# A change to a kernel

A Trainium2 kernel in Tile. Each change is traced through the code before it is run; then its result is given, and at the end why.

## The inputs

From the reference program:

~~~python
D_MODEL = 1024
BATCH = 1
SEQ = 512
DEPTH = 2
GRID_W = 64
CTX_LEN = 256
N_MIXERS = 2
N_ATTN_LAYERS = (DEPTH + N_MIXERS - 1) // N_MIXERS
N_RET_LAYERS = DEPTH // N_MIXERS
HEAD_DIM = 64
N_HEADS = D_MODEL // HEAD_DIM
N_KV_HEADS = N_HEADS // 4
GQA_GROUP = N_HEADS // N_KV_HEADS
WINDOW = 128
ATTN_BLOCK = 128
ATTN_PROJ = (N_HEADS + 2 * N_KV_HEADS) * HEAD_DIM
RET_HEADS = D_MODEL // 256
RET_QK_DIM = D_MODEL // RET_HEADS
RET_V_DIM = 2 * D_MODEL // RET_HEADS
RET_VWIDTH = 2 * D_MODEL
RET_CHUNK = 128
RET_PROJ = 2 * D_MODEL + 2 * RET_VWIDTH
D_FF = -(-8 * D_MODEL // (3 * 256)) * 256
ROPE_BASE = 10000.0
EPS = 1e-6
NEG_INF = -1e30
kernel_name = 'hybrid_swa_sink_retention_dit'
_drawn_inputs = setup_inputs
def setup_inputs(seed: int = 0) -> dict:
    key = jax.random.key(seed)
    ks = jax.random.split(key, 19)
    f32 = jnp.float32
    def nrm(k, shape, scale):
        return jax.random.normal(k, shape, f32) * scale
    gamma = 1.0 - 2.0 ** (-5.0 - np.arange(RET_HEADS))
    decay_init = jnp.asarray(np.log(gamma / (1.0 - gamma)), dtype=f32)
    return {
        'x': nrm(ks[0], (BATCH, SEQ, D_MODEL), 1.0),
        'c': nrm(ks[1], (BATCH, D_MODEL), 1.0),
        'ctx': nrm(ks[2], (BATCH, CTX_LEN, D_MODEL), 1.0),
        'c_ctx': nrm(ks[3], (D_MODEL,), 1.0),
        'ada_w': nrm(ks[4], (DEPTH, D_MODEL, 6 * D_MODEL), 0.5 * D_MODEL ** -0.5),
        'ada_b': nrm(ks[5], (DEPTH, 6 * D_MODEL), 0.02),
        'norm1_g': 1.0 + nrm(ks[6], (DEPTH, D_MODEL), 0.02),
        'norm2_g': 1.0 + nrm(ks[7], (DEPTH, D_MODEL), 0.02),
        'ffn_w_in': nrm(ks[8], (DEPTH, D_MODEL, 2 * D_FF), D_MODEL ** -0.5),
        'ffn_w_out': nrm(ks[9], (DEPTH, D_FF, D_MODEL), D_FF ** -0.5),
        'attn_w_qkv': nrm(ks[10], (N_ATTN_LAYERS, D_MODEL, ATTN_PROJ), D_MODEL ** -0.5),
        'attn_q_norm': 1.0 + nrm(ks[11], (N_ATTN_LAYERS, HEAD_DIM), 0.02),
        'attn_k_norm': 1.0 + nrm(ks[12], (N_ATTN_LAYERS, HEAD_DIM), 0.02),
        'attn_sink': nrm(ks[13], (N_ATTN_LAYERS, N_HEADS), 0.5),
        'attn_w_o': nrm(ks[14], (N_ATTN_LAYERS, N_HEADS * HEAD_DIM, D_MODEL), (N_HEADS * HEAD_DIM) ** -0.5),
        'ret_w_qkvg': nrm(ks[15], (N_RET_LAYERS, D_MODEL, RET_PROJ), D_MODEL ** -0.5),
        'ret_decay_logit': decay_init[None, None, :] + nrm(ks[16], (N_RET_LAYERS, 2, RET_HEADS), 0.01),
        'ret_gn_g': 1.0 + nrm(ks[17], (N_RET_LAYERS, RET_VWIDTH), 0.02),
        'ret_w_o': nrm(ks[18], (N_RET_LAYERS, RET_VWIDTH, D_MODEL), RET_VWIDTH ** -0.5),
    }
def setup_inputs(seed=0):
    import zlib
    import numpy as np
    out = dict(_drawn_inputs(seed))
    spreads = {}
    factors = {'norm1_g': 7.681,
     'norm2_g': 6.412,
     'attn_q_norm': 8.0,
     'attn_k_norm': 8.0,
     'attn_sink': 8.0,
     'ret_gn_g': 8.0}
    for name, (base, spread) in spreads.items():
        noise = np.random.default_rng([zlib.crc32(name.encode()), seed]).standard_normal(out[name].shape)
        drawn = base * np.exp(spread * noise) if base else spread * noise
        out[name] = jnp.asarray(drawn.astype(out[name].dtype))
    for name, factor in factors.items():
        out[name] = (out[name] * factor).astype(out[name].dtype)
    return out
~~~

## The kernel

This version passes the check below. Parts that the changes do not touch are left out, as marked.

~~~python
import math
from contextlib import ExitStack
import concourse.bass as bass
import concourse.tile as tile
from concourse import mybir
from concourse._compat import with_exitstack
F32 = mybir.dt.float32
F32R = mybir.dt.float32r
BF16 = mybir.dt.bfloat16
AF = mybir.ActivationFunctionType
ALU = mybir.AluOpType
P = 128
D = 1024
KT = D // P
SX = 512
SC = 256
HD = 64
NH = 16
NKV = 4
DFF = 2816
FT = DFF // P
FFN_GROUPS = (2, 4, 4, 4, 4, 4)
RH = 4
EPS = 1e-6
UNITS_AT = (16, 18, 20)
UNITS = (4, 5, 8)
SPLIT_AT = (2, 4)
HALVES = (slice(0, 256), slice(256, 512))
C_ADAB = 0
C_G = C_ADAB + 96
C_QG = C_G + 32
C_KG = C_QG + 1
C_SINK = C_KG + 1
C_DEC = C_SINK + 16
C_GN = C_DEC + 8
C_EPS = C_GN + 16
C_C = C_EPS + 1
N_SMALL = C_C + 16
NM = 7
PRB = 7
TTB = 6
ADA_RATE = 3.5
WO_C = "ppppvvvv"
SHIFT_AT = 3
@with_exitstack
def dit_kernel(ctx, tc, xT, cT, crow, small, consts, masks, tabs0, tabs1, jtab, adaQ, adaN, adaT, wst, out):
    nc = tc.nc
    mult, add, sub = ALU.mult, ALU.add, ALU.subtract
    PSUM = bass.MemoryType.PSUM
    NTOK = (SX, SC)
    cp = ctx.enter_context(tc.tile_pool(name="cp", bufs=1, reuse_waits="tile"))
    rp = ctx.enter_context(tc.tile_pool(name="rp", bufs=1, reuse_waits="tile"))
    psJ = ctx.enter_context(tc.tile_pool(name="psJ", bufs=1, reuse_waits="tile", space=PSUM))
    def T(pool, cols, tag, bufs, dt=F32):
        return pool.tile([P, cols], dt, tag=tag, bufs=bufs, name=tag)
    def pj(n=512):
        return T(psJ, 512, "pj", 2)[:, :n]
    sm_t = cp.tile([P, N_SMALL], F32, name="small_sb")
    cst = cp.tile([P, 256], F32, name="const_sb")
    nc.sync.dma_start(sm_t, small)
    ident, bd = cst[:, 0:128], cst[:, 128:256]
    ones = cp.tile([P, P], F32, name="ones_sb")
    nc.gpsimd.memset(ones, 1.0)
    eps = sm_t[:, C_EPS:C_EPS + 1]
    mods = {(l, s): cp.tile([P, 6, 8], F32, name=f"mod{l}{s}") for l in range(2) for s in range(2)}
    acol = {(l, s, w): cp.tile([P, 8], F32, name=f"acol{l}{s}{w}")
            for l, s, w in ((0, 0, 0), (0, 1, 0), (0, 0, 1), (0, 1, 1), (1, 0, 0), (1, 1, 0), (1, 0, 1))}
    gm2 = cp.tile([P, 32], F32, name="gm2")
    nc.vector.tensor_scalar(gm2, sm_t[:, C_G:C_G + 32], -2.0, None, op0=mult)
    qk_gain = cp.tile([P, 2], F32, name="qk_gain")
    nc.vector.tensor_scalar(qk_gain[:, 0:1], sm_t[:, C_QG:C_QG + 1], -0.25, None, op0=mult)
    nc.vector.tensor_scalar(qk_gain[:, 1:2], sm_t[:, C_KG:C_KG + 1], -2.0, None, op0=mult)
    nsink = cp.tile([P, NH], F32, name="nsink")
    nc.vector.tensor_scalar(nsink, sm_t[:, C_SINK:C_SINK + NH], -1.0, None, op0=mult)
    order = mybir.DependencyInfo(mybir.DependencyClass.NoSync, mybir.DependencyReason.DATA)
    turn = {"pre": None, "lnexp": [], "silu": []}
    def after(ins, others):
        for o in others:
            tc.add_manual_dep(ins.ins, o.ins.name, order, reason="table set turn")
    def ln_exp_turn():
        pre = nc.scalar.preload_act_table_set("natural_log_exp_and_others")
        after(pre, turn["silu"])
        turn.update(pre=pre, lnexp=[], silu=[])
    def lnexp(*args, **kw):
        ins = nc.scalar.activation(*args, **kw)
        after(ins, [turn["pre"]])
        turn["lnexp"].append(ins)
    def silu(out_, in_):
        ins = nc.scalar.activation(out_, in_, AF.Silu)
        after(ins, turn["silu"][:1] or turn["lnexp"])
        turn["silu"].append(ins)
    def fold_gain(l, s, which, d0=0, d1=8):
        g0 = (2 * l + which) * 8
        nc.vector.scalar_tensor_tensor(acol[l, s, which][:, d0:d1], mods[l, s][:, 3 * which + 1, d0:d1], 1.0,
                                       gm2[:, g0 + d0:g0 + d1], add, mult)
    wpos, wsel = [0], [0]
    def w_raw(pool=None, bufs=2):
        raw = T(pool or rp, 1024, "wraw", bufs)
        nc.sync.dma_start(raw, wst[wpos[0]])
        wpos[0] += 1
        return raw
    def w_parts(pool, own=2):
        bufs = own
        if wsel[0] % (2 + own) < 2:
            pool, bufs = rp, 2
        wsel[0] += 1
        return T(pool, 1024, "whi", bufs, F32R), T(pool, 1024, "wlo", bufs, F32R)
    def next_w(pool, own=2):
        raw = w_raw()
        hi, lo = w_parts(pool, own)
        nc.scalar.copy(hi, raw)
        nc.vector.tensor_tensor(lo, raw, hi, op=sub)
        return hi, lo
    def mm3(o, w, x, first, last):
        whi, wlo = w
        xhi, xlo = x
        nc.tensor.matmul(o, whi, xhi, start=first, stop=False)
        nc.tensor.matmul(o, wlo, xhi, start=False, stop=False)
        nc.tensor.matmul(o, whi, xlo, start=False, stop=last)
    def project(w, hs, o):
        for k in range(KT):
            mm3(o, (w[0][:, k * P:(k + 1) * P], w[1][:, k * P:(k + 1) * P]), hs[k], k == 0, k == KT - 1)
    def split(t, hi, lo):
        nc.scalar.copy(hi, t)
        return nc.vector.tensor_tensor(lo, t, hi, op=sub)
    def load_stream(s):
        res = []
        if s == 0:
            for k in range(KT):
                t = T(rp, 512, "res", 12)
                nc.sync.dma_start(t, xT[:, k, :])
                res.append(t)
        else:
            for k in range(0, KT, 2):
                t = T(rp, 512, "res", 12)
                nc.sync.dma_start(t.rearrange("p (a n) -> p a n", a=2), cT[:, k:k + 2, :])
                res += [t[:, 0:SC], t[:, SC:2 * SC]]
        return res
    def t_sq(n):
        return T(rp, 512, "sq", 2)[:, :n]
    def t_hn(n):
        return T(rp, 512, "hn", 2)[:, :n]
    def t_y(s):
        return T(rp, NTOK[s], f"y{s}", 1)
    def neg_half_rstd(y, z, tot, count):
        lnexp(y, tot, AF.Ln, scale=1.0 / count, bias=eps)
        lnexp(y, y, AF.Exp, scale=-0.5)
        nc.scalar.activation(z, y, AF.Square, scale=0.5 / math.sqrt(count))
        nc.vector.scalar_tensor_tensor(z, tot, count * EPS, z, add, mult)
        nc.vector.scalar_tensor_tensor(y, z, -0.75, y, add, mult)
    ssq = [None, None]
    def add_square(s, k, t, c=slice(None), eng=nc.vector, tmp=t_sq):
        if k == 0:
            if c.start in (None, 0):
                ssq[s] = t_y(s)
            return nc.scalar.activation(ssq[s][:, c], t[:, c], AF.Square)
        sq = tmp(NTOK[s])[:, c]
        ins = nc.scalar.activation(sq, t[:, c], AF.Square)
        eng.tensor_tensor(ssq[s][:, c], ssq[s][:, c], sq, op=add)
        return ins
    def rms(s, c=slice(None), bank=pj):
        y = ssq[s][:, c]
        n = y.shape[1]
        tot = bank()[:, :n]
        nc.tensor.matmul(tot, ones, y, start=True, stop=True)
        neg_half_rstd(y, t_sq(n), tot, D)
    def h_tiles(s):
        hi = T(rp, 512, "h", 24, F32R)
        if s == 0:
            return hi, T(rp, 512, "h", 24, F32R)
        return hi[:, 0:SC], hi[:, SC:2 * SC]
    def modulate(l, s, which, k, res, h, c=slice(None), t=None):
        y = ssq[s][:, c]
        if t is None:
            t = t_hn(y.shape[1])
        nc.vector.scalar_tensor_tensor(t, res[k][:, c], acol[l, s, which][:, k:k + 1], y, mult, mult)
        hi, lo = h[0][:, c], h[1][:, c]
        b = mods[l, s][:, 3 * which, k:k + 1]
        nc.scalar.activation(hi, t, AF.Identity, bias=b)
        return nc.vector.scalar_tensor_tensor(lo, t, b, hi, add, sub)
    def norm_mod(l, s, which, res):
        h = []
        for k in range(KT):
            h.append(h_tiles(s))
            last = modulate(l, s, which, k, res, h[k])
        return h, last
    def gated_add(s, l, part, d, o, res):
        nc.vector.scalar_tensor_tensor(res[d], o, mods[l, s][:, part, d:d + 1], res[d], mult, add)
    def cond_rows(pool):
        cr = pool.tile([P, 2048], F32, name="crow_sb")
        nc.sync.dma_start(cr, crow.broadcast_to([P, 2048]))
        for i in range(2):
            silu(cr[:, i * 1024:(i + 1) * 1024], cr[:, i * 1024:(i + 1) * 1024])
        return cr
    def ada_tile(l, part, d, streams, engines, cr, pool, bufs, behind=()):
        j = part * 8 + d
        w = T(pool, 1024, "adaw", bufs)
        nc.sync.dma_start(w, adaT[l, j])
        sums = []
        for s, e in zip(streams, engines):
            col = mods[l, s][:, part, d:d + 1]
            row = cr[:, s * 1024:(s + 1) * 1024]
            bias = sm_t[:, C_ADAB + l * 48 + j:C_ADAB + l * 48 + j + 1]
            if e == "v":
                junk = T(pool, 1024, "junk", 1, BF16)
                after(nc.vector.tensor_tensor_reduce(junk, w, row, 1.0, bias, mult, add, col), behind)
            else:
                nc.gpsimd.tensor_tensor(w, w, row, op=mult)
                def add_up(col=col, bias=bias):
                    ins = nc.scalar.activation(w, w, AF.Copy, accum_out=col)
                    nc.gpsimd.tensor_tensor(col, col, bias, op=add)
                    return ins
                sums.append(add_up)
        return sums
    A = ExitStack()
    psA = A.enter_context(tc.tile_pool(name="psA", bufs=1, reuse_waits="tile", space=PSUM))
    hp = A.enter_context(tc.tile_pool(name="hA", bufs=1, reuse_waits="tile"))
    pT = lambda: T(psA, 512, "pT", 2)
    pO = lambda: T(psA, 512, "pO", 1)
    nc.sync.dma_start(cst, consts)
    ccol = cp.tile([P, 8, 32], F32, name="ccol")
    nc.vector.memset(ccol, 0.0)
    silu(ccol[:, :, 0:2], sm_t[:, C_C:C_C + 16].rearrange("p (k s) -> p k s", s=2))
    ln_exp_turn()
    def ada_unit(u):
        part, d0 = u // 2, u % 2 * 4
        o = pj()[:, 0:P]
        for kk in range(4):
            w = T(rp, 1024, "wraw", 2)
            nc.sync.dma_start(w, adaN[u, kk])
            for a in range(2):
                for j in range(4):
# ... lines 233 to 236 left out
        nc.scalar.copy(rows, o)
        t = pj()[:, 0:P]
        nc.tensor.transpose(t, rows, ident)
        tv = t.rearrange("p (j c) -> p c j", c=32)
        for s in range(2):
            nc.vector.tensor_tensor(mods[0, s][:, part, d0:d0 + 4], tv[:, s, :],
                                    sm_t[:, C_ADAB + 4 * u:C_ADAB + 4 * u + 4], op=add)
    def ada_quarter_load(q):
        w = []
        for i in range(4):
            w.append(T(st_p, 1024, "adan", 8))
            nc.sync.dma_start(w[i], adaQ[q, i // 2, i % 2])
        return w
    def ada_quarter(q, w):
        o = pT()[:, 0:256]
        for part in range(2):
            for k2 in range(4):
                for j in range(4):
                    k = 2 * k2 + j // 2
                    c0 = (k % 4) * 256 + j % 2 * P
                    nc.tensor.matmul(o[32 * j:32 * j + 32, part * P:(part + 1) * P], ccol[:, k, :],
                                     w[2 * part + k // 4][:, c0:c0 + P], start=k2 == 0, stop=k2 == 3)
        rows = T(cp, 256, "rows", 2)
        nc.scalar.copy(rows, o)
        t = pT()[:, 0:256]
        for part in range(2):
            nc.tensor.transpose(t[:, part * P:(part + 1) * P], rows[:, part * P:(part + 1) * P], ident)
        tv = t.rearrange("p (f h d c) -> p c h f d", f=2, h=2, d=2)
        bias = sm_t[:, C_ADAB:C_ADAB + 16].rearrange("p (f d) -> p f d", f=2)[:, :, 2 * q:2 * q + 2]
        for s in range(2):
            col = mods[0, s][:, 0:2, 2 * q:2 * q + 2]
            nc.vector.tensor_tensor(col, tv[:, s, 0], bias, op=add)
            nc.vector.tensor_tensor(col, tv[:, s, 1], col, op=add)
            fold_gain(0, s, 0, 2 * q, 2 * q + 2)
    akv = A.enter_context(tc.tile_pool(name="akv", bufs=1, reuse_waits="tile"))
    psS = ExitStack()
    ps_v = psS.enter_context(tc.tile_pool(name="psS", bufs=1, reuse_waits="tile", space=PSUM))
    St = ExitStack()
    st_p = St.enter_context(tc.tile_pool(name="st", bufs=1, reuse_waits="tile"))
    h = [[], []]
    raw = []
    def load_w(pool, tag, bufs):
        raw.append(T(pool, 1024, tag, bufs))
        nc.sync.dma_start(raw[-1], wst[wpos[0]])
        wpos[0] += 1
    def split_w(pool):
        w = raw[len(wkv)]
        wkv.append((T(pool, 1024, "whi", 2, F32R), T(pool, 1024, "wlo", 2, F32R)))
        split(w, *wkv[-1])
    wkv = []
    res0 = [load_stream(0), None]
    wq = [ada_quarter_load(0)]
    load_w(rp, "wraw", 2)
    load_w(rp, "wraw", 2)
    load_w(st_p, "adan", 8)
    wq.append(ada_quarter_load(1))
    res0[1] = load_stream(1)
    load_w(st_p, "adan", 8)
    wq += [ada_quarter_load(2), ada_quarter_load(3)]
    rope0 = T(akv, 1024, "rope0", 1)
    nc.sync.dma_start(rope0.rearrange("p (a n) -> p a n", a=2), tabs0)
    mask = T(akv, NM * P, "mask", 1, BF16)
    mtmp = [t_hn(min(4, NM - i) * P) for i in range(0, NM, 4)]
    for i, mt in enumerate(mtmp):
        nc.sync.dma_start(mt, masks[:, 4 * i * P:4 * i * P + mt.shape[1]])
    kvx = [pj(), pj()]
    kvc = pO()
    kvv = [T(ps_v, 512, "kvv", 3) for _ in range(3)]
    def squares0(s):
        for k in range(KT):
            add_square(s, k, res0[s][k], tmp=(t_sq, lambda n: T(st_p, SC, "sc", 2)[:, :n])[s])
    def stats0(s):
        squares0(s)
        rms(s, bank=pT)
    def hidden0(s, *ks):
        y, ts = ssq[s], []
        for k in ks:
            h[s].append(h_tiles(s))
            ts.append(T(st_p, 512, "hs", 3)[:, :NTOK[s]])
            nc.vector.scalar_tensor_tensor(ts[-1], res0[s][k], acol[0, s, 0][:, k:k + 1], y, mult, mult)
            nc.scalar.activation(h[s][k][0], ts[-1], AF.Identity, bias=mods[0, s][:, 0, k:k + 1])
        for k, t in zip(ks, ts):
            nc.vector.scalar_tensor_tensor(h[s][k][1], t, mods[0, s][:, 0, k:k + 1], h[s][k][0], add, sub)
    def keys(s, q):
        for j in range(2):
            o = kvx[j] if s == 0 else kvc[:, j * SC:(j + 1) * SC]
            for k in (2 * q, 2 * q + 1):
                ws = slice(k * P, (k + 1) * P)
                (whi, wlo), (xhi, xlo) = wkv[j], h[s][k]
                for i, (a, b) in enumerate(((whi, xhi), (wlo, xhi), (whi, xlo))):
                    nc.tensor.matmul(o, a[:, ws], b, start=k + i == 0 and (s == 0 or j == 0),
                                     stop=k == KT - 1 and i == 2, skip_group_check=s == 1)
    def values(s, q):
        for t in ((0, 1, 2, 3), (4, 5))[s]:
            tok = slice((t - 4 * s) * P, (t - 4 * s) * P + P)
            o = kvv[t // 2][:, t % 2 * 256:t % 2 * 256 + 256]
            for k in (2 * q, 2 * q + 1):
                cs = slice((k % 4) * 256, (k % 4) * 256 + 256)
                (whi, wlo), (hi, lo) = wkv[2 + q // 2], h[s][k]
                for i, (a, b) in enumerate(((hi, whi), (hi, wlo), (lo, whi))):
                    nc.tensor.matmul(o, a[:, tok], b[:, cs], start=k + i == 0 and t % 2 == 0,
                                     stop=k == KT - 1 and i == 2, skip_group_check=True)
    with tc.manual_schedule(engines={mybir.EngineType.PE, mybir.EngineType.DVE, mybir.EngineType.Activation}):
# ... lines 340 to 350 left out
        rms(1, bank=pT)
# ... lines 352 to 374 left out
    ap = At.enter_context(tc.tile_pool(name="ap", bufs=1, reuse_waits="tile"))
# ... lines 376 to 382 left out
    def rope_key(t):
        yy = T(ap, 512, "tt", TTB)
        nc.vector.stream_shuffle(yy, t, swap16)
        nc.vector.tensor_tensor(t, t, rope0[:, 0:512], op=mult)
        nc.vector.tensor_tensor(yy, yy, rope0[:, 512:1024], op=mult)
        nc.vector.tensor_tensor(t, t, yy, op=add)
    def key_factor(i):
        tot = pT()
        nc.tensor.matmul(tot, bd, ksq[i], start=True, stop=True)
        y = T(ap, 641, "pr", PRB)[:, :512]
        neg_half_rstd(y, ksq[i], tot, HD)
        nc.vector.tensor_tensor(kn[i], kn[i], y, op=mult)
    def key_parts(e, src):
        k1, k2 = T(akv, 512, "k", 12, F32R), T(akv, 512, "k", 12, F32R)
        src = src[64 * e:64 * e + 64, :]
        nc.scalar.copy(k1[0:64, :], src)
        nc.scalar.copy(k2[64:128, :], src)
        hi_same = (k1[0:64, :], k2[64:128, :])[e]
        nc.vector.tensor_tensor(k1[64:128, :], src, hi_same, op=sub)
        nc.vector.tensor_tensor(k2[0:64, :], src, hi_same, op=sub)
        return k1, k2
    q, stats = {}, {}
    def make_q(j):
        w = next_w(ap, 1)
        qs = T(ap, 36, "qs", 4).rearrange("p (f n) -> p f n", f=3)
        sqs, o = [], [None, None]
        def part(s, k0, k1):
            if k0 == 0:
                o[s] = pj(NTOK[s])
            for k in range(k0, k1):
                mm3(o[s], (w[0][:, k * P:(k + 1) * P], w[1][:, k * P:(k + 1) * P]), h[s][k], k == 0, k == KT - 1)
# ... lines 414 to 450 left out
        def first():
            part(0, 0, 5)
        def second():
            part(0, 5, KT)
            shape(0)
            part(1, 0, 3)
        def third():
            part(1, 3, KT)
            shape(1)
# ... lines 460 to 462 left out
    with tc.manual_schedule(engines={mybir.EngineType.PE}):
# ... lines 464 to 485 left out
    psA2 = At.enter_context(tc.tile_pool(name="psA2", bufs=1, reuse_waits="tile", space=PSUM))
# ... lines 487 to 490 left out
    class Block:
        def __init__(self, g, s, b):
            self.g, self.s, self.b = g, s, b
            self.lk = list(range(max(0, b - 1), min(4, b + 2))) if s == 0 else []
            ck = [4, 5]
            self.keys = ck + self.lk if s == 0 and b == 3 else self.lk + ck
            self.pr = []
        def score(self, i):
# ... lines 499 to 533 left out
            for e in range(2):
                pt = self.pr[i - 1 + e]
                nc.gpsimd.tensor_scalar(pt[:, :n], pt[:, :n], st[:, 6 + e:7 + e], 1.0, op0=mult, op1=mult)
            if i == 3:
                self.tt = []
        def turn(self, ki):
            if ki >= len(self.keys):
                return
            tp = pT()
            for a in range(4):
                nc.tensor.transpose(tp[:, a * P:(a + 1) * P], self.pr[(0, 2, 1, 3)[a]][:, ki * P:(ki + 1) * P], ident)
            tt = T(ap, 512, "tt", TTB)
            self.last = nc.scalar.copy(tt, tp) if ki % 2 == 0 else nc.vector.tensor_copy(tt, tp)
            self.tt.append(tt)
        def output(self):
            g, s, b = self.g, self.s, self.b
            O = pO()[:, :256]
            for ki, (t, tt) in enumerate(zip(self.keys, self.tt)):
                vg = vt[t][:, g * HD:(g + 1) * HD]
                f, l = ki == 0, ki == len(self.keys) - 1
                for e in range(2):
                    ins = nc.tensor.matmul(O[64 * e:64 * e + 64, :], vg, tt[:, 256 * e:256 * e + 256], start=f, stop=l)
                    if f:
                        tc.add_manual_dep(ins.ins, self.last.ins.name, run_dep, reason="value products in one run")
# ... lines 558 to 566 left out
            if b % 2 == 0:
                o_raw[g, s, b // 2] = T(rp, 512, "res", 12)
            dst = o_raw[g, s, b // 2].rearrange("p (e b q) -> p e b q", e=2, b=2)[:, :, b % 2, :]
            nc.vector.tensor_copy(dst, O.rearrange("p (e q) -> p e q", e=2))
    def attend(g, s, b):
        blk = Block(g, s, b)
        for i in range(4):
            blk.score(i)
        for ki in range(len(blk.keys)):
            blk.turn(ki)
        blk.output()
    def split_o(g):
        for e in range(2):
            hi, lo = T(rp, 512, "h", 24, F32R), T(rp, 512, "h", 24, F32R)
            for bp in range(2):
                cs = slice(bp * 256, bp * 256 + 256)
                split(o_raw[g, 0, bp][:, e * 256:e * 256 + 256], hi[:, cs], lo[:, cs])
            o_t[0][2 * g + e] = (hi, lo)
            oc = T(rp, 512, "h", 24, F32R)
            split(o_raw[g, 1, 0][:, e * 256:e * 256 + 256], oc[:, 0:SC], oc[:, SC:])
            o_t[1][2 * g + e] = (oc[:, 0:SC], oc[:, SC:])
# ... lines 588 to 591 left out
    for e in range(2):
        kx[2 + e] = key_parts(e, kn[2])
    dec = sm_t[:, C_DEC:C_DEC + 8]
    lg = cp.tile([P, 8], F32, name="lg")
    t1 = cp.tile([P, 8], F32, name="lg_t1")
    t2 = cp.tile([P, 8], F32, name="lg_t2")
    t3 = cp.tile([P, 8], F32, name="lg_t3")
# ... lines 599 to 604 left out
    NTERM = 10
# ... lines 606 to 611 left out
    dcol = cp.tile([P, 4, RH], F32, name="dcol")
# ... lines 613 to 616 left out
    for g in range(NKV):
        for i, (s, b) in enumerate(((0, 0), (0, 1), (0, 2), (0, 3), (1, 0), (1, 1))):
            attend(g, s, b)
            if g < NKV - 1 and i in (1, 3):
                for piece in make_q(2 * g + 2 + i // 3):
                    piece()
            if 6 * g + i in UNITS_AT:
                ada_unit(UNITS[UNITS_AT.index(6 * g + i)])
            if (g, i) == SPLIT_AT:
                split_o(0)
                split_o(1)
        if g == 2:
            split_o(2)
    xr = load_stream(0)
    cres = load_stream(1)
    At.close()
    wo_p = A.enter_context(tc.tile_pool(name="wo", bufs=1, reuse_waits="tile"))
    cr = cond_rows(wo_p)
    wsel[0] = 0
    sums = []
    for d4 in range(0, KT, 4):
        w = [next_w(wo_p) for _ in range(4)]
        for s, res in ((0, xr), (1, cres)):
            for d in range(d4, d4 + 4):
                o = pj(NTOK[s])
                project(w[d - d4], o_t[s], o)
                gated_add(s, 0, 2, d, o, res)
                ins = add_square(s, d, res[d], eng=(nc.vector, nc.gpsimd)[s])
                for add_up in sums[:2]:
                    after(add_up(), [ins])
                del sums[:2]
                if s == 0:
                    for part in ((3,), (4, 3))[d // 4]:
                        sums += ada_tile(0, part, d, (0, 1), ("v", WO_C[d]), cr, wo_p, 4)
                if s == 1 and d == 4:
                    ln_exp_turn()
                    rms(0)
    assert not sums
    rms(1)
    A.close()
    def ffn(l, streams, hs, halves, extra, done, ahead=(), hm=None):
        F = ExitStack()
        psF = F.enter_context(tc.tile_pool(name="psF", bufs=1, reuse_waits="tile", space=PSUM))
        fp = F.enter_context(tc.tile_pool(name="fp", bufs=1, reuse_waits="tile"))
        count = [0]
        own = 4 if hm else 2
        sA = []
        def sums():
            q1, q2 = HALVES
            shift = mods[l, 0][:, 3]
            sh2 = T(fp, 8, "sh2", 1)
            nc.vector.tensor_tensor(sh2[:, 0:4], shift[:, 0:4], shift[:, 4:8], op=add)
            for k in range(4):
                t1, t2 = hm[k], hm[k + 4]
                nc.vector.scalar_tensor_tensor(t2[:, q2], t1[:, q2], sh2[:, k:k + 1], t2[:, q2], add, add)
                nc.vector.tensor_tensor(t1[:, q2], t1[:, q1], t1[:, q2], op=sub)
                nc.vector.scalar_tensor_tensor(t1[:, q1], t2[:, q2], shift[:, k:k + 1], t1[:, q1], sub, sub)
                nc.vector.scalar_tensor_tensor(t2[:, q1], t2[:, q1], shift[:, k + 4:k + 5], t1[:, q1], add, sub)
                for t in (t2, t1):
                    sA.append((T(fp, 512, "sA", 16, F32R), T(fp, 512, "sA", 16, F32R)))
                    split(t, *sA[-1])
        def operand_a(n):
            if isinstance(n, int):
                return lambda k: [a[:, HALVES[n % 2 if n < 3 else n == 3]] for a in sA[2 * k + (n in (2, 3))]]
            c, k0 = HALVES[n[0] == "2"], 4 * (n[1] == "2")
            return lambda k: [a[:, c] for a in hs[0][k0 + k]]
        def hidden_seven(act):
            g, u = w_raw(fp, 2), w_raw()
            b = {"11": w_parts(fp, own)}
            b["22"] = T(rp, 512, "h", 24, F32R), T(rp, 512, "h", 24, F32R)
            b["14"], b["32"] = w_parts(fp, own), w_parts(fp, own)
            l_, r_ = slice(0, 512), slice(512, 1024)
            split(g, *b["11"])
            nc.vector.tensor_tensor(g[:, l_], u[:, l_], g[:, l_], op=sub)
            split(u[:, r_], *b["22"])
            nc.vector.tensor_tensor(u[:, l_], u[:, r_], u[:, l_], op=sub)
            nc.vector.tensor_tensor(u[:, r_], u[:, r_], g[:, l_], op=sub)
            nc.vector.tensor_tensor(g[:, r_], g[:, r_], u[:, r_], op=sub)
            split(u, *b["32"])
            split(g, *b["14"])
            def product(o, a, n, c0, first):
                x = operand_a(a)
                for k in range(4):
                    ws = slice(c0 + k * P, c0 + (k + 1) * P)
                    (whi, wlo), (xhi, xlo) = (a[:, ws] for a in b[n]), x(k)
                    for i, (p, r) in enumerate(((whi, xhi), (wlo, xhi), (whi, xlo))):
                        nc.tensor.matmul(o, p, r, start=first and k + i == 0, stop=k == 3 and i == 2,
                                         skip_group_check=not first)
            X, Y, Z = (T(psF, 512, n, 2)[:, 0:SC] for n in "XYZ")
            t, up = t_hn(SX), t_sq(SX)
            e1, e2 = T(rp, 512, "res", 12), T(rp, 512, "res", 12)
            p1, z1, u2, u3 = e1[:, HALVES[0]], e1[:, HALVES[1]], e2[:, HALVES[0]], e2[:, HALVES[1]]
            product(Y, "11", "11", 0, True)
            nc.scalar.copy(p1, Y)
            product(Z, 1, "14", 0, True)
            nc.scalar.copy(z1, Z)
            product(Y, 2, "32", 512, False)
            nc.scalar.copy(u2, Y)
            product(X, "12", "11", 512, True)
            nc.vector.tensor_tensor(t[:, HALVES[0]], p1, X, op=add)
            silu(t[:, HALVES[0]], t[:, HALVES[0]])
            product(Y, 3, "32", 0, False)
            nc.scalar.copy(u3, Y)
            product(Z, 4, "22", 0, False)
            nc.vector.tensor_tensor(up[:, HALVES[0]], u2, Z, op=add)
            product(Y, "22", "14", 512, False)
            nc.vector.tensor_tensor(up[:, HALVES[1]], u3, z1, op=add)
            silu(t[:, HALVES[1]], Y)
            nc.vector.tensor_tensor(t, t, up, op=mult)
            hi, lo = T(fp, 512, "ax", 11, F32R), T(fp, 512, "ax", 11, F32R)
            split(t, hi, lo)
            act[0].append((hi, lo))
            count[0] += 1
        def hidden(act, first):
            if hm and count[0] >= 2:
                return hidden_seven(act)
            if hm and count[0] == 1:
                sums()
            w = ahead.pop(0) if ahead else [next_w(fp, own), next_w(fp, own)]
            if count[0] == SHIFT_AT:
                wsel[0] += 2
            for s, _ in streams:
                n = NTOK[s]
                if s == 0:
                    gu = None if hm else T(psF, 1024, "gu", 2)
                    hi, lo = T(fp, 512, "ax", 11, F32R), T(fp, 512, "ax", 11, F32R)
                else:
                    gu = T(psF, 512, "guc", 2)
                    hl = T(fp, 512, "ac", 6, F32R)
                    hi, lo = hl[:, 0:SC], hl[:, SC:]
                go, uo = (gu[:, 0:n], gu[:, n:2 * n]) if gu else (T(psF, 512, "X", 2), T(psF, 512, "Y", 2))
                for c in HALVES if count[0] < halves else (slice(0, n),):
                    hc = [(a[:, c], b[:, c]) for a, b in hs[s]]
                    project(w[0], hc, go[:, c])
                    project(w[1], hc, uo[:, c])
                t = (t_hn, t_sq)[s](n)
                silu(t, go)
                nc.vector.tensor_tensor(t, t, uo, op=mult)
                last = split(t, hi, lo)
                act[s].append((hi, lo))
            extra(count[0], first, fp, [last])
            count[0] += 1
        def output(act, gsz, final):
            nd = 1024 // (gsz * P)
            w = []
            def one(s, res, d):
                while len(w) * nd <= d:
                    w.append(next_w(fp, own))
                wd = w[d // nd]
                o = pj(NTOK[s])
                for k in range(gsz):
                    c0 = k * nd * P + (d % nd) * P
                    mm3(o, (wd[0][:, c0:c0 + P], wd[1][:, c0:c0 + P]), act[s][k], k == 0, k == gsz - 1)
                gated_add(s, l, 5, d, o, res)
                if final:
                    done(s, d, res[d])
            if final:
                for s, res in streams:
                    for d in range(KT):
                        one(s, res, d)
            else:
                for d in range(KT):
                    for s, res in streams:
                        one(s, res, d)
        prev = None
        for gsz in FFN_GROUPS:
            act = {s: [] for s, _ in streams}
            for f in range(gsz):
                hidden(act, f == 0)
                if f == 0 and prev is not None:
                    output(*prev, False)
            prev = (act, gsz)
        output(*prev, True)
        F.close()
    gate2 = [(0, 5, d, (0, 1)) for d in range(KT)]
    ada_q = [(1, part, d, (0, 1)) for part in (0, 1) for d in range(KT)]
    ada_q += [(1, part, d, (0,)) for part in (2, 3, 4, 5) for d in range(KT)]
    cr_f, ada_n = [None], [0]
    def ada_step(i, first, pool, behind):
        if i == 0:
            cr_f[0] = cond_rows(pool)
        for _ in range((2, 4, 2)[i] if i < 3 else 0):
            ada_tile(*gate2.pop(0), ("v", "v"), cr_f[0], pool, 2, behind)
        while not first and ada_q and ada_n[0] < ADA_RATE * (i - 2):
            l, part, d, ss = ada_q.pop(0)
            ada_n[0] += len(ss)
            ada_tile(l, part, d, ss, ("v",) * len(ss), cr_f[0], pool, 2, behind)
    def square_and_stats(s, d, t):
        add_square(s, d, t, eng=(nc.vector, nc.gpsimd)[s])
        if s == 1 and d == 1:
            ln_exp_turn()
            rms(0)
        if s == 1 and d == KT - 1:
            rms(1)
    for s in range(2):
        fold_gain(0, s, 1)
    hx, _ = norm_mod(0, 0, 1, xr)
    hc, _ = norm_mod(0, 1, 1, cres)
    ffn(0, ((0, xr), (1, cres)), (hx, hc), 0, ada_step, square_and_stats)
    for l, s, w in ((1, 0, 0), (1, 1, 0), (1, 0, 1)):
        fold_gain(l, s, w)
    wsel[0] = 0
    wq = [next_w(None), next_w(None)]
    R = ExitStack()
    psR = R.enter_context(tc.tile_pool(name="psR", bufs=1, reuse_waits="tile", space=PSUM))
    qp = R.enter_context(tc.tile_pool(name="qp", bufs=1, reuse_waits="tile"))
    pv = lambda: T(psR, 512, "pv", 2)
    h = [norm_mod(1, 0, 0, xr)[0], norm_mod(1, 1, 0, cres)[0]]
    rope1 = T(qp, 1024, "rope1", 1)
    nc.sync.dma_start(rope1.rearrange("p (a n) -> p a n", a=2), tabs1)
    cos1, sin1 = rope1[:, 0:512], rope1[:, 512:1024]
    jt = T(qp, 1152, "jt", 1)
    nc.sync.dma_start(jt, jtab)
    def rope_pair(o, tag):
        res = []
        for op, f0, f1 in ((sub, cos1, sin1), (add, sin1, cos1)):
            a, b = t_hn(SX), t_sq(SX)
            nc.vector.tensor_tensor(a, o[0], f0, op=mult)
            nc.vector.tensor_tensor(b, o[1], f1, op=mult)
            nc.gpsimd.tensor_tensor(a, a, b, op=op)
            hi, lo = T(qp, 512, tag, 4, F32R), T(qp, 512, tag, 4, F32R)
            split(a, hi, lo)
            res.append((hi, lo))
        return res
    def strips(hd):
        lf, lb = lg[:, hd:hd + 1], lg[:, 4 + hd:5 + hd]
        nlb = dcol[:, 3, hd:hd + 1]
        dx, dcx, dt_ = T(qp, 896, "dx", 1), T(qp, 640, "dcx", 1), T(qp, 640, "dt", 1)
        lnexp(dx[:, 512:896], jt[:, 128:512], AF.Exp, scale=lf)
        lnexp(dx[:, 0:384], jt[:, 0:384], AF.Exp, scale=nlb, bias=dcol[:, 2, hd:hd + 1])
        lnexp(dt_[:, 0:128], jt[:, 640:768], AF.Exp, scale=lf)
        lnexp(dt_[:, 128:256], jt[:, 768:896], AF.Exp, scale=lb)
        nc.vector.tensor_tensor(dt_[:, 0:256], dt_[:, 0:256], jt[:, 896:1152], op=mult)
        nc.vector.tensor_tensor(dx[:, 384:512], dt_[:, 0:128], dt_[:, 128:256], op=add)
        lnexp(dcx, jt[:, 0:640], AF.Exp, scale=lf, bias=dcol[:, 0, hd:hd + 1])
        lnexp(dt_, jt[:, 0:640], AF.Exp, scale=nlb, bias=dcol[:, 1, hd:hd + 1])
        nc.vector.tensor_tensor(dcx, dcx, dt_, op=add)
        return dx, dcx
    dx, dcx = strips(0)
    for hd in range(RH):
        o = []
        for i in range(2):
            w = wq[i] if hd == 0 else next_w(qp)
            oo = pj()
            project(w, h[0], oo)
            o.append(oo)
        qh = rope_pair(o, "rq")
        wk = [next_w(qp), next_w(qp)]
        o = []
        for i in range(2):
            oo = pv()
            project(wk[i], h[0], oo)
            o.append(oo)
        kh = rope_pair(o, "rk")
        kch = []
        for i in range(2):
            oo = pj()[:, :SC]
            project(wk[i], h[1], oo)
            kk = T(qp, 512, "rkc", 2, F32R)
            split(oo, kk[:, 0:SC], kk[:, SC:])
            kch.append((kk[:, 0:SC], kk[:, SC:]))
        wv = [next_w(qp) for _ in range(4)]
        acc = [T(psR, 1024, "acc", 2), T(psR, 1024, "acc", 2)]
        ov = [acc[n // 2][:, (n % 2) * 512:(n % 2) * 512 + 512] for n in range(4)]
        def scores(m):
            s = 0 if m < 4 else 1
            mm = m - 4 * s
            tok = slice(mm * P, mm * P + P)
            vo = pv()
            for k in range(KT):
                wk_ = wv[k // 2]
# ... lines 888 to 891 left out
                nc.tensor.matmul(vo, lo[:, tok], wk_[0][:, cs], start=False, stop=k == KT - 1)
            vhi, vlo = T(rp, 512, "res", 12, F32R), T(rp, 512, "res", 12, F32R)
            split(vo, vhi, vlo)
            so = pj()
            kk = kh if s == 0 else kch
            for i in range(2):
                khi, klo = kk[i]
# ... lines 899 to 901 left out
                nc.tensor.matmul(so, klo[:, tok], qhi, start=False, stop=i == 1)
            sd = T(qp, 512, "sd", 1)
            dec_ap = dx[:, 384 - 128 * mm:896 - 128 * mm] if s == 0 else dcx[:, 128 - 128 * mm:640 - 128 * mm]
            nc.vector.scalar_tensor_tensor(sd, so, 1.0 / 16.0, dec_ap, mult, mult)
            shi, slo = T(qp, 512, "ss", 4, F32R), T(qp, 512, "ss", 4, F32R)
            split(sd, shi, slo)
            return (vhi, vlo), (shi, slo)
        def accumulate(m, v, sc):
            for n in range(4):
                ns = slice(n * P, n * P + P)
                nc.tensor.matmul(ov[n], sc[0][:, ns], v[0], start=m == 0, stop=False)
                nc.tensor.matmul(ov[n], sc[0][:, ns], v[1], start=False, stop=False)
                nc.tensor.matmul(ov[n], sc[1][:, ns], v[0], start=False, stop=m == 5)
        pend = None
        for m in range(6):
            cur = scores(m)
            if pend is not None:
                accumulate(m - 1, *pend)
            pend = cur
        accumulate(5, *pend)
        if hd:
            ln_exp_turn()
        yn = []
        mv = T(qp, 24, "mv", 1)
        mean, var = mv[:, 0:8:2], mv[:, 1:8:2]
        r, z = mv[:, 8:12], mv[:, 12:16]
        for n in range(4):
            bst = T(qp, 8, "bst", 4)
            nc.vector.bn_stats(bst[:, 0:6], ov[n])
            nc.vector.bn_aggr(mv[:, 2 * n:2 * n + 2], bst[:, 0:6])
        lnexp(r, var, AF.Ln, bias=eps)
        lnexp(r, r, AF.Exp, scale=-0.5)
        nc.vector.tensor_tensor(z, r, r, op=mult)
# ... lines 935 to 937 left out
        for n in range(4):
            yt_ = T(qp, 512, "yn", 4)
            nc.vector.tensor_scalar(yt_, ov[n], mv[:, 2 * n:2 * n + 1], r[:, n:n + 1], op0=sub, op1=mult)
            yn.append(yt_)
        if hd < RH - 1:
            dx, dcx = strips(hd + 1)
        yt = []
        for e in range(4):
            w = next_w(qp)
            go = pj()
            project(w, h[0], go)
            sg = T(qp, 512, "sg", 2)
            silu(sg, go)
            tp = pv()
            for n in range(4):
                nc.tensor.transpose(tp[:, n * P:(n + 1) * P], yn[n][:, e * P:(e + 1) * P], ident)
            j = C_GN + hd * 4 + e
            nc.vector.scalar_tensor_tensor(sg, tp, sm_t[:, j:j + 1], sg, mult, mult)
            hi, lo = T(qp, 512, "yt", 8, F32R), T(qp, 512, "yt", 8, F32R)
            split(sg, hi, lo)
            yt.append((hi, lo))
        w = []
        def out_tile(d, c):
            while len(w) * 2 <= d:
                w.append(next_w(qp))
            oo = pv()[:, c]
            for k in range(4):
                c0 = k * 256 + (d % 2) * P
                mm3(oo, (w[d // 2][0][:, c0:c0 + P], w[d // 2][1][:, c0:c0 + P]),
                    (yt[k][0][:, c], yt[k][1][:, c]), k == 0, k == 3)
            nc.vector.scalar_tensor_tensor(xr[d][:, c], oo, mods[1, 0][:, 2, d:d + 1], xr[d][:, c], mult, add)
# ... lines 969 to 972 left out
        hx = [h_tiles(0) for _ in range(KT)]
        hm = [T(rp, 512, "h", 24) for _ in range(KT)]
# ... lines 975 to 983 left out
        ahead = [[next_w(None), next_w(None)]]
# ... lines 985 to 989 left out
def _cols(w, n0, n):
    return w[:, n0:n0 + n].reshape(KT, P, n).transpose(1, 0, 2).reshape(P, KT * n)
def _weight_stream(np, qkv, wo0, ffn_in, ffn_out, qkvg, wo1):
# ... lines 993 to 997 left out
    def q_tile(j):
        ch.append(_cols(qkv, 128 * j, 128))
# ... lines 1000 to 1004 left out
    for d in range(KT):
        ch.append(_cols(wo0, 128 * d, 128))
    def ffn(w_in, w_out):
        def output(f0, gsz):
            nd = 1024 // (gsz * P)
            rows = w_out[f0 * P:(f0 + gsz) * P].reshape(gsz, P, D).transpose(1, 0, 2)
            for i in range(D // (nd * P)):
                ch.append(rows[:, :, i * nd * P:(i + 1) * nd * P].reshape(P, 1024))
        f0, prev = 0, None
        for gsz in FFN_GROUPS:
            for f in range(f0, f0 + gsz):
                ch.append(_cols(w_in, 128 * f, 128))
                ch.append(_cols(w_in, DFF + 128 * f, 128))
                if f == f0 and prev is not None:
                    output(*prev)
            prev = (f0, gsz)
            f0 += gsz
        output(*prev)
    ffn(ffn_in[0], ffn_out[0])
    perm = np.concatenate([np.arange(0, 64), np.arange(128, 192), np.arange(64, 128), np.arange(192, 256)])
    for hd in range(RH):
# ... lines 1026 to 1037 left out
def _angles(np, head_dim):
    ax = head_dim // 2
    inv = (np.float32(10000.0) ** (-np.arange(0, ax, 2, dtype=np.float32) / np.float32(ax))).astype(np.float32)
    pos = np.arange(SX)
    ar = ((pos // 64).astype(np.float32)[:, None] * inv).astype(np.float64)
    ac = ((pos % 64).astype(np.float32)[:, None] * inv).astype(np.float64)
    f = np.float32
    return np.cos(ar).astype(f), np.sin(ar).astype(f), np.cos(ac).astype(f), np.sin(ac).astype(f)
# ... lines 1046 to 1058 left out
    cr, sr, cc, sc = _angles(np, 64)
# ... lines 1060 to 1062 left out
    cr, sr, cc, sc = _angles(np, 256)
# ... lines 1064 to 1096 left out
def kernel(**inputs):
# ... lines 1098 to 1103 left out
    for name, a in arrs.items():
        arrays[f"in_{name}_dram"] = a
        args.append(nc.dram_tensor(f"in_{name}_dram", a.shape, mybir.dt.from_np(a.dtype),
                                   kind="ExternalInput").ap())
    args.append(nc.dram_tensor("out_0_dram", (P, KT, SX), F32, kind="ExternalOutput").ap())
# ... lines 1109 to 1114 left out
~~~

## The check

Each version is built for the chip and then run in the instruction-level simulator with its race detector on. The run must end, and the outputs must be finite and agree with the reference within bounds. A version can fail by a data race, a semaphore race, a deadlock, NaN or inf, wrong values, a read of memory that it has not written, or a refusal by the build. The simulator fills memory that was never written with NaN and refuses most reads of bytes that still belong to an earlier tile. Tile gives a tile its slot at its first write; tiles of one tag take their slots in the order in which the code first writes them, while other ready work may be reordered; a deadlock over slots is found when the kernel is built. The race detector takes semaphore waits and drains, with what follows from them, as order. Queue order serves between TensorE's matmuls and transposes, except in the row-tile case below; on another engine it does not order a compute instruction's write after an earlier compute instruction's read, whatever the distance. It also counts as data races, when nothing orders them, two engines on one PSUM bank and 32-partition quadrant, reads included; two matmuls from different row tiles of one tiling mode into one bank and quadrant; and two Pool instructions in which different Q7 cores both read or both write the same 16 partitions, the cores being counted from each operand's start partition. A wait on an engine's compute instruction covers its earlier compute instructions. Most reads of SBUF or PSUM bytes last written under another tensor's name are refused, padding included.

## Change 1, to the kernel above

~~~diff
--- before.py
+++ after.py
@@ -22,8 +22,8 @@
 FFN_GROUPS = (2, 4, 4, 4, 4, 4)
 RH = 4
 EPS = 1e-6
-UNITS_AT = (16, 18, 20)
-UNITS = (4, 5, 8)
+UNITS_AT = (14, 16, 18, 20)
+UNITS = (4, 5, 8, 6)
 SPLIT_AT = (2, 4)
 HALVES = (slice(0, 256), slice(256, 512))
 C_ADAB = 0
@@ -40,7 +40,6 @@
 PRB = 7
 TTB = 6
 ADA_RATE = 3.5
-WO_C = "ppppvvvv"
 SHIFT_AT = 3
 @with_exitstack
 def dit_kernel(ctx, tc, xT, cT, crow, small, consts, masks, tabs0, tabs1, jtab, adaQ, adaN, adaT, wst, out):
@@ -120,6 +119,12 @@
     def project(w, hs, o):
         for k in range(KT):
             mm3(o, (w[0][:, k * P:(k + 1) * P], w[1][:, k * P:(k + 1) * P]), hs[k], k == 0, k == KT - 1)
+    def project_pair(ws, hs, os, between=None):
+        for k in range(KT):
+            for w, o in zip(ws, os):
+                mm3(o, (w[0][:, k * P:(k + 1) * P], w[1][:, k * P:(k + 1) * P]), hs[k], k == 0, k == KT - 1)
+            if k == 2 and between:
+                between()
     def split(t, hi, lo):
         nc.scalar.copy(hi, t)
         return nc.vector.tensor_tensor(lo, t, hi, op=sub)
@@ -192,26 +197,15 @@
         for i in range(2):
             silu(cr[:, i * 1024:(i + 1) * 1024], cr[:, i * 1024:(i + 1) * 1024])
         return cr
-    def ada_tile(l, part, d, streams, engines, cr, pool, bufs, behind=()):
+    def ada_tile(l, part, d, streams, cr, pool, bufs, behind=()):
         j = part * 8 + d
         w = T(pool, 1024, "adaw", bufs)
         nc.sync.dma_start(w, adaT[l, j])
-        sums = []
-        for s, e in zip(streams, engines):
-            col = mods[l, s][:, part, d:d + 1]
-            row = cr[:, s * 1024:(s + 1) * 1024]
-            bias = sm_t[:, C_ADAB + l * 48 + j:C_ADAB + l * 48 + j + 1]
-            if e == "v":
-                junk = T(pool, 1024, "junk", 1, BF16)
-                after(nc.vector.tensor_tensor_reduce(junk, w, row, 1.0, bias, mult, add, col), behind)
-            else:
-                nc.gpsimd.tensor_tensor(w, w, row, op=mult)
-                def add_up(col=col, bias=bias):
-                    ins = nc.scalar.activation(w, w, AF.Copy, accum_out=col)
-                    nc.gpsimd.tensor_tensor(col, col, bias, op=add)
-                    return ins
-                sums.append(add_up)
-        return sums
+        for s in streams:
+            junk = T(pool, 1024, "junk", 1, BF16)
+            after(nc.vector.tensor_tensor_reduce(junk, w, cr[:, s * 1024:(s + 1) * 1024], 1.0,
+                                                 sm_t[:, C_ADAB + l * 48 + j:C_ADAB + l * 48 + j + 1], mult, add,
+                                                 mods[l, s][:, part, d:d + 1]), behind)
     A = ExitStack()
     psA = A.enter_context(tc.tile_pool(name="psA", bufs=1, reuse_waits="tile", space=PSUM))
     hp = A.enter_context(tc.tile_pool(name="hA", bufs=1, reuse_waits="tile"))
@@ -633,7 +627,7 @@
     wo_p = A.enter_context(tc.tile_pool(name="wo", bufs=1, reuse_waits="tile"))
     cr = cond_rows(wo_p)
     wsel[0] = 0
-    sums = []
+    ada_wo = [(part, d) for part in (3, 4) for d in range(4, KT)]
     for d4 in range(0, KT, 4):
         w = [next_w(wo_p) for _ in range(4)]
         for s, res in ((0, xr), (1, cres)):
@@ -641,20 +635,15 @@
                 o = pj(NTOK[s])
                 project(w[d - d4], o_t[s], o)
                 gated_add(s, 0, 2, d, o, res)
-                ins = add_square(s, d, res[d], eng=(nc.vector, nc.gpsimd)[s])
-                for add_up in sums[:2]:
-                    after(add_up(), [ins])
-                del sums[:2]
-                if s == 0:
-                    for part in ((3,), (4, 3))[d // 4]:
-                        sums += ada_tile(0, part, d, (0, 1), ("v", WO_C[d]), cr, wo_p, 4)
+                add_square(s, d, res[d])
+                if ada_wo and (s or d < 4):
+                    ada_tile(0, *ada_wo.pop(0), (0, 1), cr, wo_p, 4)
                 if s == 1 and d == 4:
                     ln_exp_turn()
                     rms(0)
-    assert not sums
-    rms(1)
+    assert not ada_wo
     A.close()
-    def ffn(l, streams, hs, halves, extra, done, ahead=(), hm=None):
+    def ffn(l, streams, hs, halves, extra, done, ahead=(), hm=None, between=None):
         F = ExitStack()
         psF = F.enter_context(tc.tile_pool(name="psF", bufs=1, reuse_waits="tile", space=PSUM))
         fp = F.enter_context(tc.tile_pool(name="fp", bufs=1, reuse_waits="tile"))
@@ -728,11 +717,11 @@
             act[0].append((hi, lo))
             count[0] += 1
         def hidden(act, first):
-            if hm and count[0] >= 2:
+            if hm and count[0] >= 3:
                 return hidden_seven(act)
-            if hm and count[0] == 1:
+            w = ahead.pop(0) if ahead else [next_w(fp, own), next_w(fp, own)]
+            if hm and count[0] == 2:
                 sums()
-            w = ahead.pop(0) if ahead else [next_w(fp, own), next_w(fp, own)]
             if count[0] == SHIFT_AT:
                 wsel[0] += 2
             for s, _ in streams:
@@ -747,8 +736,11 @@
                 go, uo = (gu[:, 0:n], gu[:, n:2 * n]) if gu else (T(psF, 512, "X", 2), T(psF, 512, "Y", 2))
                 for c in HALVES if count[0] < halves else (slice(0, n),):
                     hc = [(a[:, c], b[:, c]) for a, b in hs[s]]
-                    project(w[0], hc, go[:, c])
-                    project(w[1], hc, uo[:, c])
+                    if count[0] < max(halves, 1) and s == 0:
+                        project_pair(w, hc, (go[:, c], uo[:, c]), between if count[0] == 0 else None)
+                    else:
+                        project(w[0], hc, go[:, c])
+                        project(w[1], hc, uo[:, c])
                 t = (t_hn, t_sq)[s](n)
                 silu(t, go)
                 nc.vector.tensor_tensor(t, t, uo, op=mult)
@@ -796,23 +788,24 @@
         if i == 0:
             cr_f[0] = cond_rows(pool)
         for _ in range((2, 4, 2)[i] if i < 3 else 0):
-            ada_tile(*gate2.pop(0), ("v", "v"), cr_f[0], pool, 2, behind)
+            ada_tile(*gate2.pop(0), cr_f[0], pool, 2, behind)
         while not first and ada_q and ada_n[0] < ADA_RATE * (i - 2):
             l, part, d, ss = ada_q.pop(0)
             ada_n[0] += len(ss)
-            ada_tile(l, part, d, ss, ("v",) * len(ss), cr_f[0], pool, 2, behind)
+            ada_tile(l, part, d, ss, cr_f[0], pool, 2, behind)
     def square_and_stats(s, d, t):
         add_square(s, d, t, eng=(nc.vector, nc.gpsimd)[s])
         if s == 1 and d == 1:
             ln_exp_turn()
             rms(0)
-        if s == 1 and d == KT - 1:
-            rms(1)
     for s in range(2):
         fold_gain(0, s, 1)
     hx, _ = norm_mod(0, 0, 1, xr)
-    hc, _ = norm_mod(0, 1, 1, cres)
-    ffn(0, ((0, xr), (1, cres)), (hx, hc), 0, ada_step, square_and_stats)
+    hc = []
+    def context_norm(l, which, to):
+        rms(1)
+        to += norm_mod(l, 1, which, cres)[0]
+    ffn(0, ((0, xr), (1, cres)), (hx, hc), 0, ada_step, square_and_stats, between=lambda: context_norm(0, 1, hc))
     for l, s, w in ((1, 0, 0), (1, 1, 0), (1, 0, 1)):
         fold_gain(l, s, w)
     wsel[0] = 0
@@ -821,7 +814,7 @@
     psR = R.enter_context(tc.tile_pool(name="psR", bufs=1, reuse_waits="tile", space=PSUM))
     qp = R.enter_context(tc.tile_pool(name="qp", bufs=1, reuse_waits="tile"))
     pv = lambda: T(psR, 512, "pv", 2)
-    h = [norm_mod(1, 0, 0, xr)[0], norm_mod(1, 1, 0, cres)[0]]
+    h = [norm_mod(1, 0, 0, xr)[0], []]
     rope1 = T(qp, 1024, "rope1", 1)
     nc.sync.dma_start(rope1.rearrange("p (a n) -> p a n", a=2), tabs1)
     cos1, sin1 = rope1[:, 0:512], rope1[:, 512:1024]
@@ -855,11 +848,15 @@
     dx, dcx = strips(0)
     for hd in range(RH):
         o = []
-        for i in range(2):
-            w = wq[i] if hd == 0 else next_w(qp)
-            oo = pj()
-            project(w, h[0], oo)
-            o.append(oo)
+        if hd == 0:
+            o = [pj(), pj()]
+            project_pair(wq, h[0], o, lambda: context_norm(1, 0, h[1]))
+        else:
+            for i in range(2):
+                w = next_w(qp)
+                oo = pj()
+                project(w, h[0], oo)
+                o.append(oo)
         qh = rope_pair(o, "rq")
         wk = [next_w(qp), next_w(qp)]
         o = []
~~~

### Trace

1. Hunks in order.
   - `UNITS_AT`/`UNITS` gain one entry; unit 6 is added (tags `wraw`, `pj`, `rows`).
   - `WO_C` is removed.
   - `project_pair` is new: two outputs interleaved over k, with a callback after k = 2.
   - `ada_tile` loses its Pool/Activation branch; only `tensor_tensor_reduce` on the Vector engine stays.
   - The output-projection loop uses an `ada_wo` list, puts both streams' squares on Vector, and drops `rms(1)`.
   - `ffn` gains `between`. `hidden_seven` starts at count 3, `sums()` runs at count 2, and `w` is fetched before it. The stream-0 passes of the tiles with `count[0] < max(halves, 1)` use `project_pair`.
   - `square_and_stats` drops `rms(1)`. `context_norm` does `rms(1)` and `norm_mod`, called from layer 0's FFN and from retention head 0.
   - Retention head 0 takes `o = [pj(), pj()]` and calls `project_pair` with `context_norm(1, 0, h[1])`.

2. Conditioning columns: is every column of parts 3 and 4 still written? `part, d0 = u // 2, u % 2 * 4` gives unit 4 → part 2, d 0–3; 5 → part 2, d 4–7; 8 → part 4, d 0–3; 6 → part 3, d 0–3. `ada_wo` holds (3,4)…(3,7),(4,4)…(4,7), eight items. Trips with s = 0, d = 0–3 pop four; s = 1, d = 0–3 pop four. The list is empty before d4 = 4, so the assert holds. `fold_gain(0, s, 1)` reads part 4, d 0–7: units give 0–3 and the list gives 4–7. `modulate` reads part 3, likewise whole. Part 2 is ready before the output projection, since units 4 and 5 run at blocks 14 and 16. The body of `ada_unit` and the host array behind `adaN` are partly left out; unit 6 lies below unit 8, which was already used.

3. `ada_tile` buffers: `adaw` has 4 slots in `wo_p`, `junk` one. Both streams' reductions read `w` and neither writes it now, so stream 1 sees the raw weights. The target is `mods[l, s][:, part, d:d + 1]` in SBUF. The operands have the form of the former "v" branch, and both call sites match the new signature.

4. Layer 0 FFN, first hidden tile: count = 0, halves = 0, s = 0, so `count[0] < max(halves, 1)` is true and c = slice(0, 512). `go` and `uo` are the two 512-column halves of a 1024-column `gu`, one 2 KiB bank each. Can interleaving two accumulation groups clear bits? The Trainium skill's PSUM page says `first_mm` clears the whole bank on the written quadrants; here the groups are in different banks, so neither clears the other.

5. The callback there: after k = 2, `rms(1)` takes `pj()`. The projections ahead hold `gu`, not `pj`. Earlier `pj` tiles (last output projections, `rms(0)`) have readers written before this point, so the slot comes free. `ssq[1]` was built by `add_square(1, …)` up to d = 7. Its Ln/Exp come after the `pre` of the turn at d == 4, and `silu(t, go)` is written after them and ordered behind `turn["lnexp"]`.

6. Who fills `hc` before it is read? `hs` is `(hx, hc)`, the same list object, and `to += …` extends it in place. The s = 1 pass builds `hs[s]` after the s = 0 pass, so eight entries are there. `h` slots: hx 16, hc 8 half-used tiles, 24 in all, which matches the tag.

7. Layer 1 FFN: does starting the seven-product form at tile 3 disturb the weights? `hidden_seven` takes two raw tiles, gate then up, and the plain form takes two in the same order. Both read k-blocks of 128 columns (`l_` is k 0–3, `r_` is k 4–7), so one layout serves both forms. `_weight_stream` for that layer is partly left out. `sums()` at count 2 writes `sA` before count 3 reads it, and tile 2 itself reads `hs`, not `hm`. Output pairs in `ax`: four from one group plus one from the next is ten of 11 slots.

8. Retention, head 0: `o = [pj(), pj()]`. The tag is `T(psJ, 512, "pj", 2)`, so two slots. k = 0: the first `mm3` writes o[0] and takes one slot; the second writes o[1] and takes the other. k = 1 and k = 2 continue. The callback then runs `context_norm(1, 0, h[1])` → `rms(1)` → `tot = bank()` with the default `bank=pj`. That is a third `pj` tile, first written by `nc.tensor.matmul(tot, ones, y, …)`. Which release lets it in?

9. Tag order puts `tot` after both o tiles, and it needs one of them released. A release needs all accessors, and o[0] is last read in `rope_pair(o, "rq")`, written after `project_pair` returns. Could the scheduler pull that ahead? No manual schedule is printed here, so the k = 3…7 matmuls may go ahead of `tot`, as they touch only held banks. The question is then whether the reads of o[0] and o[1] can run before `tot` exists.

10. `rope_pair` starts with `a, b = t_hn(SX), t_sq(SX)`, then `tensor_tensor(a, o[0], f0)` and `tensor_tensor(b, o[1], f1)`. Tag `hn`: `norm_mod(1, 1, 0, cres)` in the callback has eight `t_hn` tiles written earlier in code, the first by `scalar_tensor_tensor(t, res[k]…, y, mult, mult)`. Tiles of one tag are first written in code order, so `a` waits for those eight. Each of them reads `y`, the `ssq[1]` that `neg_half_rstd` rewrites from `tot`. Tag `sq`: `neg_half_rstd(y, t_sq(n), tot, D)` writes its `sq` tile before `b`, and that write too depends on `tot` through `y`.

11. The cycle is closed. `tot` needs a `pj` slot; the slot needs o[0] or o[1] read out; the read of o[0] writes an `hn` tile and the read of o[1] an `sq` tile; both tags must first serve tiles that depend on `tot`. No reordering of ready work breaks it, because every edge is a slot order or a data dependency. The old code had run `rms(1)` in the FFN's last output pass, before either o tile existed.

12. Is there another way out? `pv` is a separate tag in `psR` but is not passed as the bank, since `context_norm` has no bank argument. The earlier `pj` tiles, from layer 0's outputs and `rms(0)`, are released but free no third slot. Heads 1–3 use the old form and do not matter to this.

13. Other places: the `strips(0)` Exps and the callback's Ln/Exp share one table turn, since the latest `ln_exp_turn()` was at s == 1, d == 1 of layer 0's final pass. The squares of stream 1 remain on Pool there, reading SBUF only. No race or missing write shows up in these parts.

14. Weighing: steps 2–7 leave nothing open beyond the omitted lines. Steps 8–11 give a slot cycle on every schedule. It is met when the kernel is built, ahead of anything the simulator could report. The forecast is a deadlock over the `pj` slots in retention head 0.

Verdict before the run: it deadlocks (chance of passing: 4 in 100).

### Result

The version deadlocked.

~~~text
DeadlockException: Deadlock detected!
Tile pj_9126 (needed by I-9127, InstMatmult from kernel.py::170) is waiting for a slot of tag 'pj' (without tag= or offset=, a tile's tag is its name) of pool 'psJ' (bufs=2); all of that tag's slots are held by pj_9106, pj_9107.
Tile dx_9735 (needed by I-9738, InstActivation from kernel.py::84) is waiting for a slot of tag 'dx' (without tag= or offset=, a tile's tag is its name) of pool 'qp' (bufs=1); all of that tag's slots are held by dx_9094.
Tile dcx_9736 (needed by I-9744, InstActivation from kernel.py::84) is waiting for a slot of tag 'dcx' (without tag= or offset=, a tile's tag is its name) of pool 'qp' (bufs=1); all of that tag's slots are held by dcx_9095.
Tile wraw_9747 (needed by I-9748, InstDMACopy from kernel.py::98) is waiting for a slot of tag 'wraw' (without tag= or offset=, a tile's tag is its name) of pool 'rp' (bufs=2); all of that tag's slots are held by wraw_9370, wraw_9376.
Tile whi_9372 (needed by I-9374, InstTensorCopy from kernel.py::110) is waiting for a slot of tag 'whi' (without tag= or offset=, a tile's tag is its name) of pool 'qp' (bufs=2); all of that tag's slots are held by whi_9224, whi_9230.
Tile pv_9384 (needed by I-9385, InstMatmult from kernel.py::887) is waiting for a slot of tag 'pv' (without tag= or offset=, a tile's tag is its name) of pool 'psR' (bufs=2); all of that tag's slots are held by pv_9234, pv_9259.
If the tiles on a line above must be live at the same time, raise bufs= for their tag or give some of them another tag.
  line 1106, in kernel: with tile.TileContext(nc) as tc:
~~~

## Trying a fix

Steps 8 to 11 already found this: pj_9126 is the statistics tile `tot` of `rms(1)` in head 0's callback, and pj_9106 and pj_9107 are the pair `o = [pj(), pj()]` filling both slots (bufs=2). The dx, dcx, wraw, whi and pv lines belong to later tiles. The repair needs a bank outside `pj`; `pv` is idle there.

~~~diff
--- before.py
+++ after.py
@@ -803,6 +803,6 @@
     hx, _ = norm_mod(0, 0, 1, xr)
     hc = []
-    def context_norm(l, which, to):
-        rms(1)
+    def context_norm(l, which, to, bank=pj):
+        rms(1, bank=bank)
         to += norm_mod(l, 1, which, cres)[0]
     ffn(0, ((0, xr), (1, cres)), (hx, hc), 0, ada_step, square_and_stats, between=lambda: context_norm(0, 1, hc))
@@ -851,5 +851,5 @@
         if hd == 0:
             o = [pj(), pj()]
-            project_pair(wq, h[0], o, lambda: context_norm(1, 0, h[1]))
+            project_pair(wq, h[0], o, lambda: context_norm(1, 0, h[1], pv))
         else:
             for i in range(2):
~~~

`tot` becomes the first `pv` tile and needs no held slot, so the `hn` and `sq` tiles can finish and `rope_pair` can read both outputs. The key projections take the other `pv` slot and then that of `tot`, whose readers are done by then. PSUM totals do not change, and layer 0 keeps `pj`, where its pair holds `gu`. What remains is a fault hidden behind the build error, in unit 6's left-out host data or in layer 1's tile 2. Chance of passing: 87 in 100.

The patched version passed the check.

The run confirms that a `pv` bank for `tot` lets the build finish and that the values, with unit 6 and layer 1's plain tile 2, are within bounds; the patched version was not run on a chip. It takes `tot` out of the slot cycle and keeps the change whole. It adds an order: the second key projection of head 0 must wait for the reads of `tot`.

## Why change 1 failed

The deciding rule is that of the check: tiles of one tag are first written in the order in which the code writes them. So the scheduler cannot let `rope_pair` take its `hn` and `sq` tiles ahead of the callback's. Before the change, `rms(1)` was written in `square_and_stats`, ahead of head 0, so its `tot` came before both outputs in the `pj` tag and waited for neither.

On a chip. The build stops while the instructions are being ordered, so no program exists and nothing reaches a chip.

The trace in hindsight. The forecast was right, and steps 8 to 11 decided it.

Four side statements are false. Step 3, "both call sites": `ada_tile` is called in three places, once in the output-projection loop and twice in `ada_step`, and all three match the new signature. Step 1, "puts both streams' squares on Vector": `nc.scalar.activation` still makes the squares, and only the adds are on Vector. Step 13, "squares of stream 1 remain on Pool": again only the add into `ssq[1]` is on Pool. Step 6, "8 half-used tiles": `h_tiles(1)` returns `hi[:, 0:SC], hi[:, SC:2 * SC]` of one 512-column tile, so each of the eight tiles is fully used, one half for the high part and one for the low part; the count of 24 is not affected.

The recounts hold: eight `ada_wo` items popped by eight trips, 24 `h` tiles, ten of 11 `ax` slots. The pass of the patched version settles the doubts of steps 2 and 7, which rested partly on the left-out lines of `ada_unit`, `_weight_stream` and the host arrays.

To carry over. When work that takes a tile is moved between the first write and the last read of other tiles of the same tag, count the tiles of that tag live at that point, a default such as `bank=pj` included. If all slots are held, check whether the accesses that would free one depend on the moved work, through its data or because they must first write a tile of a tag whose earlier tiles depend on it.
